# A change to a kernel

A Trainium2 kernel in raw Bass. Each change is traced through the code before it is run; then its result is given, and at the end why.

## The inputs

From the reference program:

~~~python
D_MODEL = 1024
BATCH = 1
SEQ = 1024
DEPTH = 1
DEC_BATCH = 8
DEC_SEQ = 4
PAST_LEN = 2048
PAGE_SIZE = 128
NORM_EPS = 1e-6
SSD_D_INNER = D_MODEL
SSD_HEAD_DIM = 64
SSD_N_HEADS = SSD_D_INNER // SSD_HEAD_DIM
SSD_N_GROUPS = 4
SSD_D_STATE = 128
SSD_CONV = 4
SSD_CHUNK = 128
SSD_CONV_DIM = SSD_D_INNER + 2 * SSD_N_GROUPS * SSD_D_STATE
ATT_WINDOWS = (128, 512, 2048)
ATT_DILATIONS = (1, 4, 16)
ATT_N_GROUPS = 3
ATT_HEADS = 8
ATT_HEAD_DIM = 64
ATT_WIDTH = ATT_HEADS * ATT_HEAD_DIM
ROPE_DIM = ATT_HEAD_DIM // 4
ROPE_THETA = 500000.0
MEM_LEN = 256
MEM_HEADS = 4
MEM_HEAD_DIM = 128
MEM_WIDTH = MEM_HEADS * MEM_HEAD_DIM
N_BRANCHES = 3
IN_SIZES = (SSD_D_INNER, SSD_CONV_DIM, SSD_N_HEADS, ATT_N_GROUPS * 3 * ATT_WIDTH, ATT_WIDTH, MEM_WIDTH, MEM_WIDTH, N_BRANCHES * D_MODEL)
D_IN_PROJ = sum(IN_SIZES)
NEG_INF = -1e30
kernel_name = 'hybrid_ssd_dilated_attn_decoder_step'
~~~

The reference program's inputs, by name, type and shape:

~~~text
x_prompt: float32 [1, 1024, 1024]
x_sample: float32 [8, 4, 1024]
mem_prompt: float32 [1, 256, 1024]
cache_win128_kv: float32 [8, 128, 2, 8, 64]
cache_win512_kv: float32 [8, 512, 2, 8, 64]
cache_win2048_kv: float32 [8, 2048, 2, 8, 64]
cache_mem_kv: float32 [8, 256, 2, 4, 128]
state_conv: float32 [8, 3, 2048]
state_ssm: float32 [8, 16, 64, 128]
norm_in_w: float32 [1024]
w_in: float32 [1024, 12304]
conv_w: float32 [4, 2048]
conv_b: float32 [2048]
dt_bias: float32 [16]
a_log: float32 [16]
d_skip: float32 [16]
ssd_norm_w: float32 [1024]
mem_norm_w: float32 [1024]
w_mem_kv: float32 [1024, 1024]
w_br_ssd: float32 [1024, 1024]
w_br_att: float32 [512, 1024]
w_br_mem: float32 [512, 1024]
w_out: float32 [1024, 1024]
norm_f_w: float32 [1024]
~~~

## The kernel

This version passes the check below. Parts that the changes do not touch are left out, as marked.

~~~python
from contextlib import ExitStack
import numpy as np
import concourse.bass as bass
from concourse import mybir
F32 = mybir.dt.float32
F32R = mybir.dt.float32r
ALU = mybir.AluOpType
ACT = mybir.ActivationFunctionType
AX = mybir.AxisListType.X
P = 128
D = 1024
KT8 = D // P
SEQ = 1024
NB = SEQ // P
BS, TS = 8, 4
NS = BS * TS
TOK = SEQ + NS
MEM = 256
HEADS, HD = 8, 64
AW = HEADS * HD
MH, MD = 4, 128
GROUPS = ((128, 1), (512, 4), (2048, 16))
NG = len(GROUPS)
SH, SP, SG, SN = 16, 64, 4, 128
CONV = 4
CD = D + 2 * SG * SN
C_Z, C_XBC, C_DT = 0, D, D + CD
C_QKV = C_DT + SH
C_ZATT = C_QKV + NG * 3 * AW
C_QMEM = C_ZATT + AW
C_ZMEM = C_QMEM + MH * MD
C_GATE = C_ZMEM + MH * MD
EPS = 1e-6
CW = 256
THIRD = TOK // 3
OROW = AW + 2 * HEADS
HROW = OROW // 2
HH = HEADS // 2
NFT = 48
FT_XBC, FT_GATE, FT_QMEM, FT_ZMEM = 0, 16, 40, 44
# ... lines 41 to 86 left out
CONST, CONST_AT = constants()
NCONST = CONST.shape[1]
NAMES = ['x_prompt', 'x_sample', 'mem_prompt', 'cache_win128_kv', 'cache_win512_kv', 'cache_win2048_kv',
         'cache_mem_kv', 'state_conv', 'state_ssm', 'norm_in_w', 'w_in', 'conv_w', 'conv_b', 'dt_bias', 'a_log',
         'd_skip', 'ssd_norm_w', 'mem_norm_w', 'w_mem_kv', 'w_br_ssd', 'w_br_att', 'w_br_mem', 'w_out', 'norm_f_w']
N_MEM_FILL, N_TAIL_FILL, N_SAMPLE_FILL = 8, 2, 8
PASSES = ((1, 4),)
PASS_AT = {1: 0}
def plan():
    chunks, sched = [], []
    def chunk(kind, detail, src, col):
        chunks.append((kind, detail, src, col))
        return len(chunks) - 1
# ... lines 100 to 105 left out
    fill_src += [("z", i, "w_in", C_Z + CW * i) for i in range(4)]
    fill_src += [("feat", FT_GATE + 2 * i, "w_in", C_GATE + CW * i) for i in list(range(4, 12)) + list(range(4))]
    def project(n):
        kind = chunks[n][0]
# ... lines 110 to 113 left out
        elif kind == "feat":
            steps = [("feat", n, f, j) for f in range(2) for j in range(3)]
            if chunks[n][1] < FT_GATE:
                steps = steps[:4] + [("silu", n, 0)] + steps[4:] + [("silu", n, 1)]
        else:
# ... lines 119 to 121 left out
    def unit(*u):
        units.append(u)
        return len(units) - 1
    def beside(todo, fillers):
        steps = []
        for n in fillers:
            steps += [[s] for s in project(n) + [("split", n)]]
        return around(todo, steps)
    def heads_steps(qkv):
        steps, waiting = [], []
        for n in qkv:
            kind = chunks[n][0]
            for t in range(NB + 1):
                now = [waiting.pop(0)] if len(waiting) >= 3 or (kind == "v" and waiting) else []
                steps.append(now + [("tok", n, t)])
                if kind != "v" and t < NB:
                    waiting.append(("turn", n, t))
            steps.append([("split", n)])
        return steps
    def around(todo, steps):
        groups = []
        for i in range(len(todo) + 1):
            cur, old = todo[i:i + 1], todo[i - 1:i] if i else []
            groups.append([("scores", a) for a in cur] + [("ptrans", a) for a in old])
            groups.append([("softmax", a) for a in cur])
            groups.append([("pv", a) for a in old])
        return spread(groups, steps)
    def spread(groups, steps):
        out, done = [], 0
        for i, g in enumerate(groups):
            out += g
            upto = len(steps) * (i + 1) // len(groups)
            for step in steps[done:upto]:
                out += step
            done = upto
        return out
# ... lines 158 to 173 left out
    def take(k):
        got = []
        for _ in range(k):
            if fill_src:
                got.append(chunk(*fill_src.pop(0)))
        return got
# ... lines 180 to 195 left out
    def gate_steps(k):
        steps = []
        for n in take(k):
            steps += [[s] for s in project(n) + [("split", n)]]
        return steps
# ... lines 201 to 208 left out
    for n, x in enumerate(sets):
        group.append(("skey", n))
        weight += 1 if x[3] is not None else (TS if x[0] == "att" else 2)
        if weight >= 4:
            side.append(group)
# ... lines 214 to 257 left out
def build_program(nc, io, outs):
# ... lines 259 to 304 left out
    for s in feats:
        feat_no.setdefault((s[1], s[2]), len(feat_no))
    is_conv = {k: chunks[k[0]][1] < FT_GATE for k in feat_no}
    conv_no = {}
    for k in feat_no:
# ... lines 310 to 318 left out
    def half_free(g, h):
        return n_mem if g == 0 else first_att[g - 1, h] + NB
# ... lines 321 to 329 left out
    def place_of(u, k):
        return (k - sum(u >= at for at in perm_at.values()) % 2) % KT8
    with ExitStack() as ctx:
        def sem(name):
            return ctx.enter_context(nc.semaphore(name))
        def sb(stack, name, shape, dt=F32):
            return stack.enter_context(nc.sbuf_tensor(name, shape, dt))
        def dram(name, shape):
            return nc.dram_tensor(name, shape, F32, kind="Internal").ap()
        featT = dram("feat_T", [NFT, P, TOK])
        zrow = dram("z_rows", [TOK, D])
        zarow = dram("z_att_rows", [TOK, AW])
# ... lines 342 to 344 left out
        tailT = dram("tail_T", [16, P, 35])
        accT = dram("acc_T", [KT8, P, TOK])
        bank = [ctx.enter_context(nc.psum_tensor(f"bank{i}", [P, 512], F32)) for i in range(8)]
        con = sb(ctx, "con", [P, NCONST])
        def table(name):
            a, b = CONST_AT[name]
            return con[:, a:b]
# ... lines 352 to 407 left out
        QT = sb(area, "QT", [P, 4, SEQ])
        KTt = sb(area, "KT", [P, 4, SEQ])
        V = sb(area, "V", [P, NB, AW])
# ... lines 411 to 419 left out
        NRING = 6
# ... lines 421 to 452 left out
        yBl = sb(area, "y_s_lo", [P, KT8, TOK], F32R)
        gate2 = sb(area, "gate2", [P, TOK])
        acc2 = sb(area, "acc2", [P, TOK])
        yraw2 = sb(area, "yraw2", [P, TOK])
        acc1 = sb(area, "acc1", [P, TOK])
# ... lines 458 to 520 left out
        def wsrc(n):
            _, _, src, col = chunks[n]
            if src == "att+mem":
                halves = [io["w_br_att"][:, col:col + CW], io["w_br_mem"][:, col:col + CW]]
            else:
                halves = [io[src][512 * i:512 * i + 512, col:col + CW] for i in range(2)]
            return [a.rearrange("(k p) n -> p k n", p=P) for a in halves]
        def token_cols(buf, k, g, b):
            if g == 2 and PASSES[PASS_AT.get(2, 0)][1] == 4:
                lo = 2 * P * (b % 4) + b // 4
                return buf[:, k, lo:lo + 2 * P - 1:2]
            return buf[:, k, P * b:P * b + P]
        def kv_rows(g, b, kv, c0, n):
            out = outs[2 + g].rearrange("a t s h d -> (a t) s (h d)")[:, kv, c0:c0 + n]
            if g == 0:
                return [(0, P, out)] if b == NB - 1 else []
            if g == 1:
                return [(0, P, out.rearrange("(i r) c -> r i c", r=4)[b // 2])] if b % 2 else []
            return [(0, P, out.rearrange("(i r) c -> r i c", r=8)[b])]
        def perm_pairs(i, buf, spare):
            at = range(KT8) if i % 2 == 0 else range(KT8 - 1, -1, -1)
            steps = [(buf[:, a, :], buf[:, b, :].bitcast(F32)) for a, b in zip(at, at[1:])]
            return steps + [(buf[:, at[-1], :], spare)]
        def perm_from(i):
            return 0 if i % 2 == 0 else KT8 - 1
        def perm_out(i, dst):
            old, new = PASSES[i]
            if old == 4 and new == 8:
                return dst[:, 0:SEQ].rearrange("p (e r n) -> p r e n", e=2, r=4)
            return dst[:, 0:SEQ].rearrange("p (r n) -> p r n", r=new if old == 1 else SEQ // old)
        def perm_in(i, src):
            old, new = PASSES[i]
            if old == 4 and new == 8:
                return src[:, 0:SEQ].rearrange("p (r n e) -> p r e n", e=2, r=4)
            return src[:, 0:SEQ].rearrange("p (n r) -> p r n", r=new if old == 1 else SEQ // old)
# ... lines 556 to 568 left out
        def feat_done_stores(k):
            return 16 * (k // 2)
        n_qz = 2 * MH
        def qz_stored(eng):
            for j in range(2):
                eng.wait_ge(s_fst[j], 16 * n_qz // 2)
        def kept(ft):
            return qmem[:, ft - FT_QMEM, :] if ft < FT_ZMEM else zmem[:, ft - FT_ZMEM, :]
        def norm_src(i):
            if i < 2:
                return io["mem_prompt"].rearrange("a (n p) d -> (a n) p d", p=P)[i], P
            if i < 10:
                return io["x_prompt"].rearrange("a (n p) d -> (a n) p d", p=P)[i - 2], P
            return io["x_sample"].rearrange("b t d -> (b t) d"), NS
        def norm_dst(i, hi, q):
            ks = slice(4 * q, 4 * q + 4)
            if i < 2:
                return (memTh if hi else memTl)[:, ks, P * i:P * i + P]
            n = P if i < 10 else NS
            return (hTh if hi else hTl)[:, ks, P * (i - 2):P * (i - 2) + n]
        def keys(a):
            u = units[a]
            if u[0] == "mem":
                return 2, None, 0
            _, g, b, _ = u
            if g == 2:
                return 1, "two", b
            if b == 0 or (g == 1 and b % 2 == 0):
                return 1, "diag", b
            return 2, "prev", b - 1
# ... lines 599 to 643 left out
        s_eb = sem("s_eb")
        s_ec = sem("s_ec")
        s_gs = sem("s_gs")
        s_eld = [sem(f"s_eld{i}") for i in range(2)]
        s_en = sem("s_en")
        s_eo = sem("s_eo")
        s_es = sem("s_es")
        s_est = [sem(f"s_est{i}") for i in range(2)]
        s_et = sem("s_et")
        s_fs = sem("s_fs")
        s_fst8 = sem("s_fst8")
        s_ft = sem("s_ft")
        s_g1 = sem("s_g1")
        s_kv = [sem(f"s_kv{i}") for i in range(6)]
        s_m = sem("s_m")
        s_mgd = sem("s_mgd")
        s_mge = sem("s_mge")
        s_mgl = [sem(f"s_mgl{i}") for i in range(2)]
        s_mgm = sem("s_mgm")
        s_mgs = [sem(f"s_mgs{i}") for i in range(2)]
        s_mgt = sem("s_mgt")
        s_mgx = sem("s_mgx")
        s_mh = sem("s_mh")
        s_ml = sem("s_ml")
        s_par = sem("s_par")
        s_p1 = sem("s_p1")
        s_p1st = [sem(f"s_p1st{i}") for i in range(2)]
        s_pjv = sem("s_pjv")
        s_s0 = sem("s_s0")
        s_s0a = sem("s_s0a")
        s_s0p = sem("s_s0p")
        s_sa = sem("s_sa")
        s_sb1 = sem("s_sb1")
        s_sb2 = sem("s_sb2")
        s_sc5 = sem("s_sc5")
        s_sc6 = sem("s_sc6")
        s_skA = sem("s_skA")
        s_qsh = sem("s_qsh")
        s_qsl = sem("s_qsl")
        s_qb = sem("s_qb")
        s_km = sem("s_km")
        s_kr = sem("s_kr")
        s_od = sem("s_od")
        s_oT = sem("s_oT")
        s_skD = sem("s_skD")
        s_sks = sem("s_sks")
        s_skt = sem("s_skt")
        s_sm = sem("s_sm")
        s_sn = sem("s_sn")
        s_snc = sem("s_snc")
        s_snp = sem("s_snp")
        s_so = sem("s_so")
        s_sost = sem("s_sost")
        s_sp = sem("s_sp")
        s_spz = sem("s_spz")
        s_sqc = sem("s_sqc")
        s_sqt = sem("s_sqt")
        s_sv = sem("s_sv")
        s_sx = sem("s_sx")
        s_szt = sem("s_szt")
        s_tl = sem("s_tl")
# ... lines 705 to 737 left out
        def fraw_of(c):
            return fraw_a if c % 2 == 0 else fraw_b
        def kv_loads(i):
            return 16 * len(range(i, 2 * len(sets), NRING))
        def odiag(j):
            return turned_rows[:, AW * j:AW * j + AW]
        def prev_slot(b):
            return yst[:, :, :] if b % 2 else xflat[:, D:2 * D].rearrange("p (i n) -> p i n", i=8)
        def btb(b):
            return (Lflat if b % 2 == 0 else xflat)[0:NS, 512:1024]
        def sprev(b):
            return state if b % 2 == 0 else xdt
        def snew(b):
            return (Lflat[:, D:2 * D] if b % 2 == 0 else yo[:, :]).rearrange("p (i n) -> p i n", i=8)
        def ya_slot(k):
            return (yraw, acc1, acc0)[k % 3][:, :]
        def acc_of(ft):
            return acc0 if ft in (0, 2, 4) else acc1
        raw_gates = [chunks[s[1]][1] + s[2] for s in sched[sched.index(("ssd_dA",)):] if s[0] == "feat" and s[3] == 2]
        gate_no, n_sig = {}, 0
        for ft in range(KT8):
            n_sig += sum(FT_GATE + 8 * (i + 1) + ft in raw_gates for i in range(2))
            gate_no["p1", ft] = n_sig
        for ft in range(KT8):
            n_sig += FT_GATE + ft in raw_gates
            gate_no["p2", ft] = n_sig
        yb_at = (0, 1, 2, 0, 1, 2, 0, 0)
        acc_use = [sum((f in (0, 2, 4)) == (ft in (0, 2, 4)) for f in range(ft)) for ft in range(KT8)]
        n_acc = (3, 5)
        def yb_slot(k):
            return (yraw2, gate2, acc2)[yb_at[k]][:, :]
        def yst_of(c):
            return yst if c < NB else yst2
        def Lm_of(c, q):
            if c < NB:
                return Lm[:, 4 * q:4 * q + 4, :]
            return Lflat[0:NS, P * q:P * q + P].rearrange("p (h n) -> p h n", h=4)
        def D_of(c, q):
            m = P if c < NB else NS
            return bank[3 + q % 2][0:m, 0:4 * m].rearrange("p (h n) -> p h n", h=4)
# ... lines 778 to 781 left out
        def wait_row_stores(eng, s):
            for i in range(4):
                eng.wait_ge(s_row[i], 16 * stored_before[slots_before[s]][i])
            for i in range(2):
                eng.wait_ge(s_ost[i], 16 * o_stores_before[-1][i])
        def wait_part1_stores(eng):
            eng.wait_ge(s_vst, 16 * v_stores_total)
            for i in range(4):
                eng.wait_ge(s_row[i], 16 * stored_before[-1][i])
            for i in range(2):
                eng.wait_ge(s_fst[i], feat_done_stores(stored_feats["sout", 2] - 2 + 1 - i))
                eng.wait_ge(s_ost[i], 16 * o_stores_before[-1][i])
            for i in range(2):
                eng.wait_ge(s_tail[i], 16 * 16)
        def gates_stored(eng):
            for i in range(2):
                eng.wait_ge(s_fst[i], 16 * ((len(feat_no) - i + 1) // 2))
        def merge_free(eng):
            eng.wait_ge(s_pv, len(units))
        def late_free(eng):
            eng.wait_ge(s_sost, 32)
            eng.wait_ge(s_sv, len(sets))
        def last_free(eng):
            eng.wait_ge(s_tls, 16 * 9)
            for i in range(2):
                eng.wait_ge(s_est[i], 16 * BS // 2)
        block = ctx.enter_context(nc.Block())
        @block.sync
        def _(sp):
            def load_prev(b):
                src = io["state_ssm"][b].rearrange("h p n -> (h p) n").rearrange("(i q) n -> q i n", q=P)
                sp.dma_start(prev_slot(b), src).then_inc(s_eld[b % 2], 16)
            for s in sched:
# ... lines 815 to 846 left out
                elif s[0] == "sprep":
                    g = s[1]
                    if g == 0:
# ... lines 850 to 854 left out
                        for h in range(MH):
                            sp.dma_start(mq[:, h, :], featT[FT_QMEM + h, :, SEQ:]).then_inc(s_spz, 16)
                            sp.dma_start(mzs[:, h, :], featT[FT_ZMEM + h, :, SEQ:]).then_inc(s_spz, 16)
                        sp.dma_start(zas[0:NS, :], zarow[SEQ:]).then_inc(s_spz, 16)
                    else:
# ... lines 860 to 887 left out
                elif s[0] == "yal":
                    k = s[1]
                    if k == 0:
                        late_free(sp)
                    if k >= 3:
                        sp.wait_ge(s_yal, k - 2)
                    sp.dma_start(ya_slot(k), yT[8 + k]).then_inc(s_kv[k % 3], 16)
                    if k == 7:
                        gates_stored(sp)
                        for i in range(2):
                            sp.dma_start(gate1[:, i, :], featT[FT_GATE + 8 * (i + 1)]).then_inc(s_g1, 16)
                elif s[0] == "yb":
                    k = s[1]
                    if k == 0:
                        last_free(sp)
                        for i in range(2):
                            sp.wait_ge(s_yst[i], 16 * (5 - i))
                    if yb_at[k] in yb_at[:k]:
                        old = max(x for x in range(k) if yb_at[x] == yb_at[k])
                        sp.wait_ge(s_yal, KT8 + old + 1)
                    sp.dma_start(yb_slot(k), yT[k]).then_inc(s_kv[yb_at[k]], 16)
                elif s[0] == "p1" and s[3] == 0 and s[4] == 0:
                    ft = chunks[s[1]][1] + s[2]
                    if ft == 0:
                        continue
                    sp.wait_ge(s_p1, ft)
                    for i in range(2):
                        sp.dma_start(gate1[:, i, :], featT[FT_GATE + 8 * (i + 1) + ft]).then_inc(s_g1, 16)
                elif s[0] == "p2" and s[3] == 0:
                    ft = chunks[s[1]][1] + s[2]
                    if ft == 0:
                        sp.wait_ge(s_yal, KT8 + 6)
                        for i in range(2):
                            sp.wait_ge(s_p1st[i], 16 * n_acc[i])
                    else:
                        sp.wait_ge(s_m, 3 * ft)
                    sp.dma_start(gate2[:, :], featT[FT_GATE + ft]).then_inc(s_g1, 16)
                    sp.dma_start(acc2[:, :], accT[ft]).then_inc(s_g1, 16)
                elif s == ("ssd", 0, 0) or s[0] == "ssd" and s[2] == 3 and s[1] < NB:
                    c = s[1] + 1 if s[2] else 0
                    if c == 0:
                        late_free(sp)
                    else:
                        sp.wait_ge(s_do, c)
                    if c < NB:
                        sp.dma_start(xc[:, :, :], featT[0:16, :, P * c:P * c + P].rearrange("f p n -> p f n")).then_inc(s_xc, 16)
                    else:
                        sp.dma_start(xcs, featT[0:16, :, SEQ:].rearrange("f p n -> p f n")).then_inc(s_xc, 16)
                        load_prev(0)
                    if c == 0:
                        sp.dma_start(zt[:, :], zrow[0:P]).then_inc(s_zt, 16)
                elif s[0] == "ssd" and s[2] == 4 and s[1] < NB:
                    c = s[1] + 1
                    sp.wait_ge(s_dyd, c)
                    m = P if c < NB else NS
                    sp.dma_start(zt[0:m, :], zrow[P * c:P * c + m]).then_inc(s_zt, 16)
                elif s == ("ssd", NB, 0):
                    for i in range(2):
                        sp.wait_ge(s_yst[i], 16 * 4)
                    load_prev(1)
                elif s[0] == "ssd_sb" and s[1] + 2 < BS:
                    sp.wait_ge(s_en, s[1] + 1)
                    load_prev(s[1] + 2)
                elif s[0] == "tail":
                    late_free(sp)
                    sp.dma_start(tails, tailT.rearrange("f p n -> p f n")).then_inc(s_tl, 16)
                elif s[0] == "out":
                    _, n, t = s
# ... lines 956 to 966 left out
        def _(pool):
# ... lines 968 to 975 left out
            for s in sched:
                if s[0] == "tok":
# ... lines 978 to 989 left out
                    else:
                        c = slot_of[s]
                        if not slot_stores[c]:
                            continue
                        if kind in ("q", "k"):
# ... lines 995 to 1018 left out
                elif s[0] == "feat" and s[3] == 2:
# ... lines 1020 to 1028 left out
                    elif ft >= FT_QMEM:
                        pool.dma_start(featT[ft, :, SEQ:], kept(ft)[:, SEQ:]).then_inc(s_fst[k % 2], 16)
                    else:
                        pool.dma_start(featT[ft], fstage[:, k % 2, :]).then_inc(s_fst[k % 2], 16)
                elif s[0] == "silu":
                    k = feat_no[(s[1], s[2])]
                    pool.wait_ge(s_silu, conv_no[(s[1], s[2])] + 1)
                    pool.dma_start(featT[chunks[s[1]][1] + s[2]], fstage[:, k % 2, :]).then_inc(s_fst[k % 2], 16)
                elif s[0] == "pv":
                    a = s[1]
# ... lines 1039 to 1066 left out
                elif s[0] == "p1" and s[3] == 1 and s[4] == 2:
                    ft = chunks[s[1]][1] + s[2]
                    pool.wait_ge(s_p1, ft + 1)
                    pool.dma_start(accT[ft], acc_of(ft)[:, :]).then_inc(s_p1st[ft not in (0, 2, 4)], 16)
                elif s[0] == "ssd" and s[2] == 0:
                    c = s[1]
# ... lines 1073 to 1121 left out
            for i in range(2):
                pool.wait_ge(s_p1st[i], 16 * n_acc[i])
            pool.wait_ge(s_y, 16 * (NB + 1))
        @block.scalar
        def _(act):
            nchain = [0]
            def link(ins):
                nchain[0] += 1
                ins.then_inc(s_act, 1)
                act.wait_ge(s_act, nchain[0])
            def split_hi(n):
                act.wait_ge(s_w, 32 * (n + 1))
                if n >= 2:
                    act.wait_ge(s_pj, chunk_end[n - 2])
                act.activation(w_hi[:, n % 2, :, :], w_raw[:, :, :], ACT.Copy).then_inc(s_whi, 1)
            for s in sched:
# ... lines 1138 to 1334 left out
                elif s[0] == "yb":
# ... lines 1336 to 1338 left out
                    if k == 6:
                        act.wait_ge(s_p1st[0], 16 * n_acc[0])
                    act.activation(yBh[:, k, :], yb_slot(k), ACT.Copy).then_inc(s_yah, 1)
                elif s[0] == "ssd":
                    _, c, q = s
                    m = P if c < NB else NS
                    if q == 0:
                        act.wait_ge(s_dt, c + 1)
                        if c == 0:
                            act.wait_ge(s_tlt, 1)
                        else:
                            act.wait_ge(s_dyd, c)
                            act.wait_ge(s_ds, 2 * c)
                        act.activation(xtok[0:m, 0:512], bank[3][0:m, :], ACT.Copy)
                        act.activation(xtok[0:m, 512:D], bank[4][0:m, :], ACT.Copy).then_inc(s_dxt, 1)
                        act.wait_ge(s_db, c + 1)
                        act.activation(btok[0:m, :], bank[5][0:m, :], ACT.Copy).then_inc(s_dbt, 1)
                    elif q in (1, 2):
                        for qq in (2 * q - 2, 2 * q - 1):
                            act.wait_ge(s_ddf, 4 * c + qq + 1)
                            l = Lm_of(c, qq)
                            act.activation(l, l, ACT.Exp).then_inc(s_dL, 1)
                    elif q == 5:
                        act.wait_ge(s_dyd, c + 1)
                        act.activation(yo[0:m, :], yy[0:m, :], ACT.Square, accum_out=small[0:m, 32 + c:33 + c]).then_inc(s_sq, 1)
                        act.wait_ge(s_var, n_norm + c + 1)
                        act.activation(small[0:m, 32 + c:33 + c], small[0:m, 32 + c:33 + c], ACT.Sqrt).then_inc(s_rstd, 1)
                    elif q == 6:
                        act.wait_ge(s_xt, n_norm + c + 1)
                        if c >= 1:
                            act.wait_ge(s_yst[(c - 1) % 2], 16 * ((c - 1) // 2 + 1))
                        for i in range(2):
                            ins = act.activation(yst_of(c)[:, 4 * i:4 * i + 4, 0:m],
                                                 bank[3 + i][:, :].rearrange("p (k n) -> p k n", k=4)[:, :, 0:m], ACT.Copy)
                        ins.then_inc(s_dys, 1)
                elif s[0] == "ssd_state":
                    act.wait_ge(s_ft, 1)
                    for i in range(2):
                        act.activation(Lflat[:, 512 * i:512 * i + 512], bank[3 + i][:, :], ACT.Copy).then_inc(s_fs, 1)
                elif s[0] == "ssd_sb":
                    b = s[1]
                    act.wait_ge(s_et, b + 1)
                    if b >= 2:
                        act.wait_ge(s_eo, b - 1)
                    act.activation(sprev(b)[:, 0:512], bank[3][:, :], ACT.Copy)
                    act.activation(sprev(b)[:, 512:D], bank[4][:, :], ACT.Copy).then_inc(s_ec, 1)
                elif s[0] == "ssd_st":
                    act.wait_ge(s_eo, BS)
                    act.activation(yoT[:, :, :], bank[7][:, 0:KT8 * NS].rearrange("p (i n) -> p i n", i=KT8), ACT.Copy).then_inc(s_ec, 1)
                elif s[0] == "p1" and s[3] == 0 and s[4] == 0:
                    ft = chunks[s[1]][1] + s[2]
                    act.wait_ge(s_g1, 32 * (ft + 1))
                    for i in range(2):
                        if FT_GATE + 8 * (i + 1) + ft in raw_gates:
                            act.activation(gate1[:, i, :], gate1[:, i, :], ACT.Sigmoid).then_inc(s_gs, 1)
                elif s[0] == "tail":
                    late_free(act)
                    act.wait_ge(s_tlt, 1)
                    for i in range(4):
                        act.activation(Lflat[0:35, 512 * i:512 * i + 512], bank[3 + i][0:35, :], ACT.Copy).then_inc(s_tle, 1)
                elif s[0] == "p2":
                    _, n, f, j = s
                    ft = chunks[n][1] + f
                    x = 3 * ft + j
                    if j == 0 and FT_GATE + ft in raw_gates:
                        act.wait_ge(s_g1, 32 * KT8 + 32 * (ft + 1))
                        act.activation(gate2[:, :], gate2[:, :], ACT.Sigmoid).then_inc(s_gs, 1)
                    act.wait_ge(s_m, x + 1)
                    act.activation(mTh[:, ft, THIRD * j:THIRD * j + THIRD], yraw2[:, THIRD * j:THIRD * j + THIRD], ACT.Copy).then_inc(s_mh, 1)
                elif s[0] == "out" and chunks[s[1]][1] == 3:
                    t = s[2]
                    m = P if t < NB else NS
                    act.wait_ge(s_pjv, first_out + out_no[s] + 1)
                    if t:
                        act.wait_ge(s_sq, n_norm + NB + 1 + t)
                    act.activation(osq[0:m, :], orows[0:m, t, :], ACT.Square, accum_out=small[0:m, 44 + t:45 + t]).then_inc(s_sq, 1)
                    act.wait_ge(s_var, n_norm + NB + 1 + t + 1)
                    act.activation(small[0:m, 44 + t:45 + t], small[0:m, 44 + t:45 + t], ACT.Sqrt).then_inc(s_rstd, 1)
        @block.vector
        def _(dve):
            nchain = [0]
            def link(ins):
                nchain[0] += 1
                ins.then_inc(s_dve, 1)
                dve.wait_ge(s_dve, nchain[0])
            def split_lo(n):
                dve.wait_ge(s_whi, n + 1)
                dve.tensor_tensor(w_lo[:, n % 2, :, :], w_raw[:, :, :], w_hi[:, n % 2, :, :].bitcast(F32),
                                  ALU.subtract).then_inc(s_wlo, 1)
            where = [(g, tok) for n in range(n_att) for _, g, tok in key_prods[n]]
            def sum_heads(x):
                g, tok = where[x]
                dve.wait_ge(s_km, x + 1)
                dve.tensor_reduce(sT[:, g, 8 * tok:8 * tok + 8], prod[:, x % 2, :].rearrange("p (h d) -> p h d", h=HEADS),
                                  AX, ALU.add).then_inc(s_kr, 1)
            link(dve.memset(fraw_a[:, 0:3], 0.0))
            link(dve.memset(dtv[:, P:], 0.0))
            dve.wait_ge(s_const, 32)
            for s in sched:
# ... lines 1438 to 1725 left out
                    for half in range(2):
                        ns = slice(16 * half, 16 * half + 16)
                        dve.tensor_tensor(ysam[:, 0, :, ns], o[:, 0, half], zT[:, :, ns], ALU.mult)
                        ins = dve.tensor_tensor(ysam[:, 1, :, ns], o[:, 1, half], mzs[:, :, ns], ALU.mult)
                    ins.then_inc(s_so, 1)
                elif s[0] == "ssd_setup":
                    late_free(dve)
                    dve.wait_ge(s_s0a, 1)
                    dve.wait_ge(s_dte, 2)
                    bc = lambda i: hrow[:, i, :].unsqueeze(1).broadcast_to([P, 9, SH])
                    v3 = lambda i: sc[:, i, :].rearrange("p (c h) -> p c h", h=SH)
                    link(dve.tensor_tensor(v3(8), dtv[:, :].rearrange("p (c h) -> p c h", h=SH), bc(0), ALU.add))
                    link(dve.tensor_scalar(sc[:, 7, :], sc[:, 8, :], -1.0, None, ALU.mult))
                    dve.tensor_tensor(sc[:, 7, :], sc[:, 7, :], sc[:, 8, :], ALU.max).then_inc(s_s0, 1)
                    dve.wait_ge(s_s0a, 2)
                    dve.tensor_scalar(sc[:, 7, :], sc[:, 9, :], 1.0, None, ALU.add).then_inc(s_s0, 1)
                    dve.wait_ge(s_s0, 2)
                    link(dve.tensor_scalar(sc[:, 5, :], sc[:, 7, :], -1.0, None, ALU.add))
                    link(dve.tensor_tensor(sc[:, 5, :], sc[:, 9, :], sc[:, 5, :], ALU.subtract))
                    link(dve.reciprocal(sc[:, 6, :], sc[:, 7, :]))
                    link(dve.tensor_tensor(sc[:, 5, :], sc[:, 5, :], sc[:, 6, :], ALU.mult))
                    dve.wait_ge(s_s0a, 3)
                    link(dve.tensor_tensor(sc[:, 5, :], sc[:, 5, :], sc[:, 4, :], ALU.add))
                    link(dve.scalar_tensor_tensor(sc[:, 0, :], sc[:, 8, :], 0.0, sc[:, 5, :], ALU.max, ALU.add))
                    link(dve.tensor_tensor(v3(1), v3(0), bc(1), ALU.mult))
                    link(dve.tensor_scalar(sc[:, 1, :], sc[:, 1, :], -1.0, None, ALU.mult))
                    link(dve.tensor_copy(yo[0:NS, :].rearrange("p (h d) -> p h d", h=SH),
                                         sc[0:NS, 1, P:].unsqueeze(2).broadcast_to([NS, SH, SP])))
                    dve.memset(state[:, :], 0.0).then_inc(s_s0, 1)
                elif s[0] == "ssd_dA":
                    dve.wait_ge(s_s0p, 1)
                    dve.tensor_copy(sc[:, 2, 0:P], bank[6][:, 0:P])
                    dve.tensor_copy(sc[0:NS, 2, P:], bank[6][0:NS, P:144])
                    dve.tensor_copy(sc[:, 5, 0:P], bank[6][:, 256:384])
                    dve.tensor_copy(sc[0:NS, 5, P:], bank[6][0:NS, 384:400])
                    link(dve.tensor_copy(cdraw, bank[7][:, 0:64]))
                    dve.tensor_tensor(sc[:, 4, 0:P], sc[:, 5, 0:P], sc[:, 2, 0:P], ALU.subtract)
                    dve.tensor_tensor(sc[0:NS, 4, P:], sc[0:NS, 5, P:], sc[0:NS, 2, P:], ALU.subtract).then_inc(s_s0, 1)
                    dve.wait_ge(s_s0a, 4)
                    dve.tensor_tensor(sc[:, 6, 0:P], sc[:, 0, 0:P], sc[:, 4, 0:P], ALU.mult)
                    link(dve.tensor_tensor(sc[0:NS, 6, P:], sc[0:NS, 0, P:], sc[0:NS, 4, P:], ALU.mult))
                elif s[0] == "ya":
                    k = s[1]
                    dve.wait_ge(s_yah, k + 1)
                    dve.tensor_tensor(yAl[:, k, :], ya_slot(k), yAh[:, k, :].bitcast(F32), ALU.subtract).then_inc(s_yal, 1)
                elif s[0] == "yb":
                    k = s[1]
                    dve.wait_ge(s_yah, KT8 + k + 1)
                    dve.tensor_tensor(yBl[:, k, :], yb_slot(k), yBh[:, k, :].bitcast(F32), ALU.subtract).then_inc(s_yal, 1)
                elif s[0] == "p1":
                    _, n, f, br, j = s
                    ft = chunks[n][1] + f
                    u = proj[s]
                    cols = slice(THIRD * j, THIRD * j + THIRD)
                    dve.wait_ge(s_pj, u + 1)
                    dve.wait_ge(s_g1, 32 * (ft + 1))
                    if gate_no["p1", ft]:
                        dve.wait_ge(s_gs, gate_no["p1", ft])
                    acc1 = acc_of(ft)
                    psum = bank[u % 3][:, 0:THIRD]
                    if br == 0:
                        if acc_use[ft] and j == 0:
                            dve.wait_ge(s_p1st[ft not in (0, 2, 4)], 16 * acc_use[ft])
                        elif j == 0:
                            dve.wait_ge(s_yal, KT8)
                        dve.tensor_tensor(acc1[:, cols], psum, gate1[:, 0, cols], ALU.mult).then_inc(s_pjv, 1)
                    else:
                        dve.tensor_tensor(gate1[:, 1, cols], psum, gate1[:, 1, cols], ALU.mult).then_inc(s_pjv, 1)
                        dve.wait_ge(s_pjv, u - n_act_proj + 1)
                        ins = dve.tensor_tensor(acc1[:, cols], acc1[:, cols], gate1[:, 1, cols], ALU.add)
                        if j == 2:
                            ins.then_inc(s_p1, 1)
                            dve.wait_ge(s_p1, ft + 1)
                elif s[0] == "p2":
                    _, n, f, j = s
                    ft = chunks[n][1] + f
                    u = proj[s]
                    x = 3 * ft + j
                    cols = slice(THIRD * j, THIRD * j + THIRD)
                    dve.wait_ge(s_pj, u + 1)
                    dve.wait_ge(s_g1, 32 * KT8 + 32 * (ft + 1))
                    dve.wait_ge(s_gs, gate_no["p2", ft])
                    if x >= 3:
                        dve.wait_ge(s_ml, x - 2)
                    dve.tensor_tensor(yraw2[:, cols], bank[u % 3][:, 0:THIRD], gate2[:, cols], ALU.mult).then_inc(s_pjv, 1)
                    dve.wait_ge(s_pjv, u - n_act_proj + 1)
                    dve.tensor_tensor(yraw2[:, cols], yraw2[:, cols], acc2[:, cols], ALU.add).then_inc(s_m, 1)
                    dve.wait_ge(s_mh, x + 1)
                    ins = dve.tensor_tensor(mTl[:, ft, cols], yraw2[:, cols], mTh[:, ft, cols].bitcast(F32), ALU.subtract).then_inc(s_ml, 1)
                elif s[0] == "ssd":
                    _, c, q = s
                    m = P if c < NB else NS
                    h0 = SH * c
                    per_head = lambda k: sc[0:m, k, h0:h0 + SH].unsqueeze(2).broadcast_to([m, SH, SP])
                    heads = lambda t: t[0:m, :].rearrange("p (h d) -> p h d", h=SH)
                    if q == 0:
                        dve.wait_ge(s_db, c + 1)
                        if c >= 1:
                            dve.wait_ge(s_dM, 4 * c)
                        up = (table("upper") if c < NB else table("upper_s"))[0:m, 0:m]
                        dve.tensor_tensor(CBm[0:m, :, 0:m], bank[6][0:m, 0:4 * m].rearrange("p (g n) -> p g n", g=SG),
                                          up.unsqueeze(1).broadcast_to([m, SG, m]), ALU.mult).then_inc(s_dcb, 1)
                        dve.wait_ge(s_dxt, c + 1)
                        if c >= 1:
                            dve.wait_ge(s_dy, c)
                            if c < NB:
                                dve.wait_ge(s_ds, 2 * c)
                        dve.tensor_tensor(heads(xdt), heads(xtok), per_head(0), ALU.mult)
                        if c == NB:
                            dve.wait_ge(s_ds, 2 * NB)
                        dve.tensor_tensor(heads(xdec), heads(xtok), per_head(6), ALU.mult).then_inc(s_dxd, 1)
# ... lines 1837 to 1883 left out
                        def next_state(i):
                            if i == 0:
                                dve.wait_ge(s_pool, 2 * c + 2)
                            dve.wait_ge(s_ds, 2 * c + i + 1)
                            dve.tensor_tensor(state[:, 512 * i:512 * i + 512], state[:, 512 * i:512 * i + 512],
                                              bank[6][:, :], ALU.add).then_inc(s_dsn, 1)
# ... lines 1890 to 1938 left out
        def _(pe):
            ident = table("ident")
            pe.wait_ge(s_const, 32)
            def bank_free(u):
                if u >= 3:
                    pe.wait_ge(s_pjev, u - 2)
            def three(out, xh, xl, wh, wl, nk, signal=None):
                for k in range(nk):
                    pe.matmul(out, xh(k), wh(k), start=(k == 0), stop=False)
                    pe.matmul(out, xh(k), wl(k), start=False, stop=False)
                    ins = pe.matmul(out, xl(k), wh(k), start=False, stop=(k == nk - 1))
                return ins
            def perm_done(i):
                pe.wait_ge(s_prmh, KT8 * (i + 1))
                pe.wait_ge(s_prml, KT8 * (i + 1))
            def sample_off(b):
                pe.wait_ge(s_ec, b + 1)
                for i in range(8):
                    ins = pe.matmul(bank[7][:, NS * i + TS * b:NS * i + TS * b + TS], sprev(b)[:, P * i:P * i + P],
                                    xcs[:, 12 + i // 2, TS * b:TS * b + TS], start=True, stop=True)
                ins.then_inc(s_eo, 1)
            started = set()
            for s in sched:
# ... lines 1962 to 1994 left out
                elif s[0] in ("tok", "feat"):
                    n = s[1]
                    slot = n % 2
                    u = proj[s]
                    if n not in started:
                        started.add(n)
                        pe.wait_ge(s_wlo, n + 1)
# ... lines 2002 to 2213 left out
                        p = pT[:, half, r0:r0 + 32] if g == 0 else pTm[:, g - 1, b, t, :]
                        ins = pe.matmul(out[r0:r0 + 32, :], p, kvring[:, q % NRING, :], start=False, stop=final, skip_group_check=True)
                    else:
                        ins = pe.matmul(bank[5 + half][r0:r0 + 32, :], mP[:, g, b, :], kvring[:, q % NRING, :], start=first, stop=final,
                                        skip_group_check=True)
                    ins.then_inc(s_sv, 1)
                elif s[0] == "sout":
                    if s[1] == 0:
                        for i in range(4):
                            ins = pe.transpose(bank[7][:, 256 + NS * i:256 + NS * i + NS], zas[0:NS, P * i:P * i + P], ident[0:NS, 0:NS])
                        ins.then_inc(s_szt, 1)
                        continue
                    half = s[1] - 1
                    for j, name in enumerate(("tok_att", "tok_mem")):
                        pe.wait_ge(s_od, 2 * half + j + 1)
                        for i in range(4):
                            c0 = 128 * j + 64 * half + 16 * i
                            ins = pe.matmul(bank[7][:, c0:c0 + 16], odiag(j)[:, P * i:P * i + P], table(name), start=True, stop=True)
                        ins.then_inc(s_oT, 1)
                elif s[0] == "ssd_dA":
                    pe.wait_ge(s_s0, 3)
                    pe.wait_ge(s_tle, 4)
                    pe.wait_ge(s_so, 1)
                    dA = sc[:, 1, :]
                    pe.matmul(bank[6][:, 0:P], table("upper"), dA[:, 0:P], start=True, stop=True)
                    pe.matmul(bank[6][0:NS, P:144], table("upper_s")[0:NS, :], dA[0:NS, P:], start=True, stop=True)
                    pe.matmul(bank[6][:, 256:384], table("ones"), dA[:, 0:P], start=True, stop=True)
                    pe.matmul(bank[6][0:NS, 384:400], table("same_s")[0:NS, :], dA[0:NS, P:], start=True, stop=True)
                    for i in range(8):
                        ins = pe.matmul(bank[7][:, 8 * i:8 * i + 8], yo[0:NS, P * i:P * i + P], table("same_b")[0:NS, :], start=True, stop=True)
                    ins.then_inc(s_s0p, 1)
                elif s[0] in ("p1", "p2", "out"):
                    n = s[1]
                    slot = n % 2
                    u = proj[s]
                    if n not in started:
                        started.add(n)
                        pe.wait_ge(s_wlo, n + 1)
                    if s[0] == "p1" and u == n_act_proj:
                        pe.wait_ge(s_yal, KT8)
                    if s[0] == "p2" and s[2:] == (0, 0) and chunks[n][1] == 0:
                        pe.wait_ge(s_yal, KT8 + KT8)
                        pe.wait_ge(s_tle, 4)
                    if s[0] == "out" and out_no[s] == 0:
                        pe.wait_ge(s_ml, 3 * KT8)
                    if u - 3 < n_act_proj:
                        pe.wait_ge(s_pjev, u - 2)
                    else:
                        pe.wait_ge(s_pjv, u - 2 - n_act_proj)
                    if s[0] == "out":
                        t = s[2]
                        m = P if t < NB else NS
                        c0 = P * t
                        ins = three(bank[u % 3][0:m, 0:CW], lambda k: mTh[:, k, c0:c0 + m], lambda k: mTl[:, k, c0:c0 + m],
                                    lambda k: w_hi[:, slot, k, :], lambda k: w_lo[:, slot, k, :], KT8)
                    else:
                        f, j = s[2], s[-1]
                        k0 = 4 * s[3] if s[0] == "p1" else 0
                        yh, yl = (yAh, yAl) if s[0] == "p1" else (yBh, yBl)
                        ins = three(bank[u % 3][:, 0:THIRD],
                                    lambda k: w_hi[:, slot, k0 + k, P * f:P * f + P], lambda k: w_lo[:, slot, k0 + k, P * f:P * f + P],
# ... lines 2275 to 2314 left out
                        def state_part(i):
                            if i == 0:
                                pe.wait_ge(s_dcb, c + 1)
                            else:
                                pe.wait_ge(s_dsn, 2 * c + 1)
                            for g in (2 * i, 2 * i + 1):
                                ins = pe.matmul(bank[6][:, 256 * (g % 2):256 * (g % 2) + 256], btok[:, P * g:P * g + P],
                                                xdec[:, 256 * g:256 * g + 256], start=True, stop=True)
                            ins.then_inc(s_ds, 1)
# ... lines 2324 to 2347 left out
                elif s[0] == "ssd_state":
                    pe.wait_ge(s_dsn, 2 * NB)
                    pe.wait_ge(s_dys, NB)
                    for i in range(8):
                        ins = pe.transpose(bank[3 + i // 4][:, P * (i % 4):P * (i % 4) + P], state[:, P * i:P * i + P], ident)
                    ins.then_inc(s_ft, 1)
                elif s[0] == "ssd_sb":
                    b = s[1]
# ... lines 2356 to 2387 left out
OUTS = [(1, SEQ, D), (BS, TS, D), (1, 128, 2, HEADS, HD), (1, 512, 2, HEADS, HD), (1, SEQ, 2, HEADS, HD),
        (1, MEM, 2, MH, MD), (1, CONV - 1, CD), (1, SH, SP, SN), (BS, TS, 2, HEADS, HD), (BS, TS, 2, HEADS, HD),
        (BS, TS, 2, HEADS, HD), (BS, CONV - 1, CD), (BS, SH, SP, SN)]
def kernel(**inputs):
    import concourse.bacc as bacc
    from concourse.bass_utils import run_bass_kernel_spmd
    nc = bacc.Bacc("TRN2", target_bir_lowering=False, num_devices=1)
    arrays = {f"in_{name}": np.ascontiguousarray(inputs[name]) for name in NAMES}
    arrays["in_const"] = CONST
    io = {name[3:]: nc.dram_tensor(name, a.shape, mybir.dt.from_np(a.dtype), kind="ExternalInput").ap()
          for name, a in arrays.items()}
    outs = [nc.dram_tensor(f"out_{i}", shape, F32, kind="ExternalOutput").ap() for i, shape in enumerate(OUTS)]
    build_program(nc, io, outs)
    r = run_bass_kernel_spmd(nc, [arrays], core_ids=[0])
    return tuple(r.results[0][f"out_{i}"] for i in range(len(OUTS)))
~~~

## The check

Each version is built for the chip and then run in the instruction-level simulator with its race detector on. The run must end, and the outputs must be finite and agree with the reference within bounds. A version can fail by a data race, a semaphore race, a deadlock, NaN or inf, wrong values, a read of memory that it has not written, or a refusal by the build. The simulator fills memory that was never written with NaN and refuses most reads of bytes that still belong to an earlier tile.

## Change 1, to the kernel above

~~~diff
--- before.py
+++ after.py
@@ -917,10 +917,9 @@
                     ft = chunks[s[1]][1] + s[2]
                     if ft == 0:
                         sp.wait_ge(s_yal, KT8 + 6)
-                        for i in range(2):
-                            sp.wait_ge(s_p1st[i], 16 * n_acc[i])
                     else:
                         sp.wait_ge(s_m, 3 * ft)
+                    sp.wait_ge(s_p1st[ft not in (0, 2, 4)], 16 * (acc_use[ft] + 1))
                     sp.dma_start(gate2[:, :], featT[FT_GATE + ft]).then_inc(s_g1, 16)
                     sp.dma_start(acc2[:, :], accT[ft]).then_inc(s_g1, 16)
                 elif s == ("ssd", 0, 0) or s[0] == "ssd" and s[2] == 3 and s[1] < NB:
~~~

### Trace

1. The single hunk is in the sync queue's `p2`, `s[3] == 0` branch.
 - Removed, at ft 0 only: `s_p1st[0]` >= 16*3 and `s_p1st[1]` >= 16*5.
 - Added, at every ft: `sp.wait_ge(s_p1st[ft not in (0, 2, 4)], 16 * (acc_use[ft] + 1))`.
 - It stands before the loads of `gate2` and `acc2` (from `accT[ft]`), which both raise `s_g1`. No buffer, bank or shape changes.

2. Values. `acc_use` counts the earlier ft of the same class: ft 0..7 gives 0,0,1,1,2,2,3,4. The waits are therefore:
 - ft 0: sem0 >= 16; ft 1: sem1 >= 16
 - ft 2: sem0 >= 32; ft 3: sem1 >= 32
 - ft 4: sem0 >= 48; ft 5: sem1 >= 48
 - ft 6: sem1 >= 64; ft 7: sem1 >= 80

 The last values, 48 and 80, equal `n_acc = (3, 5)` times 16. The index agrees with pool's `s_p1st[ft not in (0, 2, 4)]`.

3. Does sem0 >= 32 really mean that store 2 landed? The Trainium skill's DMA page warns that two DMAs in flight on one semaphore can fill each other's count. Pool issues store ft after `s_p1` >= ft+1. DVE, before ft 2's first write to acc0, waits `s_p1st[...]` >= 16*`acc_use[ft]` = 16, so store 0 is complete before store 2 can be issued. Likewise ft 3 waits 16, ft 5 waits 32, ft 6 waits 48, ft 7 waits 64 on sem1. One store per semaphore is in flight at a time, so each multiple of 16 has exactly one meaning.

4. DRAM read after write: the load of `accT[0]` follows sem0 >= 16 (store 0), a middle load `accT[3]` follows sem1 >= 32 (stores 1 and 3), the last, `accT[7]`, follows sem1 >= 80. A store of row 7 beside a load of row 0 touches disjoint DRAM rows. Closed.

5. Deadlock? All eight thresholds are implied by the two waits that formerly stood at ft 0. The new program waits for nothing more than the old one did, only later. No cycle can be new.

6. Destinations at ft 0: `gate2` and `acc2` are yb slots 1 and 2 with last users k=4 and k=5. `s_yal` >= KT8+6 = 14 covers both subtractions, each after ACT's copy through `s_yah`. At ft >= 1, `s_m` >= 3*ft follows the last add from `acc2`, and the multiply reading `gate2` precedes it with a `s_pjv` wait. Closed.

7. What else did the removed waits give? All stores done implied `s_p1` = 8, so every `gate1` load had been consumed before the first `gate2` load. `s_g1` is shared: could DVE's p1 ft 7 wait, 32*8 = 256, be filled by p2 loads? The old ft 0 wait forces all p1 entries ahead of p2 on sync, so the ft 7 `gate1` loads were issued first, but issue is not completion. The remaining order comes from yb: sync's k=7 load waits `s_yal` >= KT8+7 = 15, provided it precedes p2, so DVE has passed yb 6. If p1 ft 7's first step precedes yb 6 on DVE, 256 was already met by the gate1 loads alone. ACT's wait has the same closure, since its yb 6 copy precedes DVE's.

8. The order of yb and p1 lies in left-out lines of `plan`. Printed facts: yb 0 needs all nine SSD y stores and every sample state store (`last_free`), so it is late; ACT's yb 6 needs store 4 complete. p1 depends only on yA and may fill SSD time. This makes p1 ft 7 starting before yb 6 likely, without proving it. The suspicion stays as a residual risk of a semaphore race.

9. Could an early p2 overwrite acc1 while store 7 is reading it? p2 writes `yraw2`, `mTh` and `mTl`. `yraw2` and `acc1` are separate allocations shown side by side; the addresses of `mTh` and `mTl` are left out. For acc0, ACT has its own wait, `if k == 6: act.wait_ge(s_p1st[0], 16 * n_acc[0])`, so the known reuse there does not lean on the sync wait. No printed line shows mT over acc1.

10. Later phases: PE's `out` matmuls start after `s_ml` >= 24, which needs p2 ft 7 and ft 4, hence sem1 >= 80 and sem0 >= 48; sync's own `out` entries come after its p2 waits for the same two values. Anything reused there is still ordered after all stores. Pool's final waits on both totals remain too.

11. Weighing: the per-row dependency is exact, counts are unambiguous and no wait is stronger than before. The riskiest access is the early load of `acc2` from `accT[0]`, closed by sem0 >= 16. What remains is the shared `s_g1` and the unseen mT placement, neither shown to fail. The forecast is a pass.

Verdict before the run: it passes the check (chance of passing: 73 in 100).

### Result

The version failed with a semaphore race.

~~~text
SemaphoreRace: Activation (I-4008) waits for semaphore $182 s_g1 >= 256, which can be met by SP (I-777) (incremented it to 240), SP (I-778) (incremented it to 256) and also by SP (I-784) (incremented it to 272), SP (I-785) (incremented it to 288): on hardware the wait may pass after either.
~~~

## Trying a fix

Steps 7 and 8 found it: `s_g1` is shared. ACT's `p1` wait at ft 7 asks 256. SP's `gate1` pair raises it to 240 and 256; `gate2` and `acc2` at ft 0 raise it to 272 and 288. The removed waits implied `s_p1` >= 8.

~~~diff
--- before.py
+++ after.py
@@ -918,4 +918,5 @@
                     if ft == 0:
                         sp.wait_ge(s_yal, KT8 + 6)
+                        sp.wait_ge(s_p1, KT8)
                     else:
                         sp.wait_ge(s_m, 3 * ft)
~~~

DVE's eighth `s_p1` increment follows its own `s_g1` >= 256, so the `p2` increments are ordered after all those that ACT's wait counted; that suffices wherever ACT stands. The old waits implied `s_p1` = 8, so no new cycle arises, and the per-row store waits stay. The remaining risk is an unseen buffer, perhaps `mTh` or `mTl`, over `acc1` while its last stores still read it. Chance of passing: 83 in 100.

The patched version passed the check.

The run confirms that ordering the first `p2` loads after `s_p1` >= 8 removes the race; the patched version was not run on a chip. The patch cures the fault and keeps the per-row store waits. It gives up only an overlap: the ft 0 loads of `gate2` and `acc2` can no longer run beside DVE's last `p1` work. The feared reuse of `acc1` did not show.

## Why change 1 failed

A wait for at least a count is safe from a later increment that is ordered after the wait, or after the increments which the wait counted. Before the change, `s_p1st[1]` >= 80 gave the second order: it needed the store of ft 7, hence DVE's own pass of 256.

The Trainium skill's DMA page gives the danger: DMAs in flight on one semaphore can fill each other's count. A chip could be harmed: engine completions of `gate2` could bring 256 before `gate1` has landed, and stale gates would be read (not run).

The trace in hindsight. Step 7 found the shared `s_g1` and the exact threshold, then rested on a condition: "so DVE has passed yb 6. If p1 ft 7's first step precedes yb 6 on DVE, 256 was already met". The conditional is true, but its condition was never shown, and "ACT's wait has the same closure" rested on a like condition for the engine that failed.

The wait at `p2` ft 0 itself, `s_yal` >= 14, proves only yb 5. The 15 at yb 7 helps only if yb 7 precedes `p2` on sync and the ft 7 wait of ACT or of DVE precedes that engine's yb 6. The message shows that this did not hold.

Printed code did not settle it: ACT's yb 6 waits for `s_p1st[0]` >= 48, which puts it after `p1` ft 4 but does not place it against ft 7. Step 8 then called the favourable order "likely", in part because `p1` "depends only on yA", overlooking gates and weights. Step 11 weighed an open edge as a pass. Its "counts are unambiguous" holds for `s_p1st` but not for `s_g1` at 256, and the riskiest place was that wait, not the load of `accT[0]`. The mT placement doubt of step 9 brought no fault: the patched version passed with the relaxed store waits in place.

To carry over. When a wait is relaxed, list every semaphore shared across the phases it separated. For each wait of the old phase, look for an edge to the first new increment, either from that wait or from the increments that it counts. With neither edge a semaphore race is to be expected, as at ACT's wait here; where an edge could lie only in left-out lines, the case is open and should not be weighed as closed.
